# A change to a kernel

A Trainium2 kernel in Tile for eight cores. Each change is traced through the code before it is run; then its result is given, and at the end why.

## The inputs

From the reference program:

~~~python
D_MODEL = 1024
BATCH = 1
SEQ = 256
DEPTH = 2
MIX_WIDTH = D_MODEL
ATT_WIDTH = MIX_WIDTH // 2
FOURIER_WIDTH = MIX_WIDTH - ATT_WIDTH
N_HEADS = 8
HEAD_DIM = ATT_WIDTH // (2 * N_HEADS)
V_HEAD_DIM = 2 * HEAD_DIM
N_FGROUPS = 4
FGROUP_DIM = FOURIER_WIDTH // N_FGROUPS
IN_COLS = 3 * ATT_WIDTH + FOURIER_WIDTH
D_FF = ((8 * D_MODEL + 3 * 256 - 1) // (3 * 256)) * 256
Q_BLOCK = 128
LN_EPS = 1e-5
SUBLN_EPS = 1e-5
ALPHA = (2.0 * DEPTH) ** 0.25
BETA = (8.0 * DEPTH) ** -0.25
LAMBDA_STD = 0.1
DEPTH_2 = 1
N_ATTN_HEADS = 8
HEAD_DIM_2 = 64
ATTN_WIDTH = N_ATTN_HEADS * HEAD_DIM_2
N_CONV_GROUPS = 8
CONV_GROUP_DIM = 64
CONV_WIDTH = N_CONV_GROUPS * CONV_GROUP_DIM
CONV_KSIZE = 3
D_FF_2 = 2816
N_SUBLAYERS = 3
N_MOD = 3
EPS = 1e-6
FFN_RES_WEIGHT = 0.5
MIX_IN_WIDTH = 3 * CONV_WIDTH + 3 * ATTN_WIDTH + 2 * D_MODEL
_drawn_inputs = setup_float32
def setup_float32(seed=0):
    out = dict(first_inputs(seed))
    for name, value in second_inputs(seed + 1).items():
        if name != "x":
            out[name + "_2"] = value
    return out
def setup_float32(seed=0):
    import zlib
    import numpy as np
    out = dict(_drawn_inputs(seed))
    spreads = {}
    factors = {'ln_in_g': 4.515,
     'ln_in_b': 3.253,
     'lam_params': 4.548,
     'subln_g': 8.0,
     'b_f': 8.0,
     'ln1_g': 3.511,
     'ln1_b': 3.409,
     'ln2_g': 3.604,
     'ln2_b': 3.498,
     'norm1_g_2': 8.0,
     'norm2_g_2': 7.262,
     'b_merge_2': 8.0,
     'norm3_g_2': 64.0,
     'final_g_2': 7.961,
     'w_attn_out_2': 3.144}
    for name, (base, spread) in spreads.items():
        noise = np.random.default_rng([zlib.crc32(name.encode()), seed]).standard_normal(out[name].shape)
        drawn = base * np.exp(spread * noise) if base else spread * noise
        out[name] = __import__('jax').numpy.asarray(drawn.astype(out[name].dtype))
    for name, factor in factors.items():
        out[name] = (out[name] * factor).astype(out[name].dtype)
    return out
def setup_inputs():
    return {k: jnp.asarray(v).astype(jnp.bfloat16) for k, v in setup_float32(0).items()}
~~~

## The kernel

This version passes the check below. Parts that the changes do not touch are left out, as marked.

~~~python
import math
import numpy as np
import ml_dtypes
import concourse.bass as bass
from concourse import mybir
BF = mybir.dt.bfloat16
HF = mybir.dt.float16
F32 = mybir.dt.float32
I32 = mybir.dt.int32
ALU = mybir.AluOpType
ACT = mybir.ActivationFunctionType
AX = ("core_a", "core_b", "hbm")
ALPHA = 4.0 ** 0.25
NG = 2
N = 16
TG = 128
MF = [(0, 128), (128, 128), (224, 128)]
MAGIC = float(0x5F3759DF)
def input_shard_spec():
    return {
        "x": (None, AX, None),
        "w_f": (None, ("core_a", "core_b"), None, "hbm"),
# ... lines 23 to 33 left out
def _bf(a):
    return np.ascontiguousarray(np.asarray(a, np.float32).astype(ml_dtypes.bfloat16))
def _hf(a):
    return np.ascontiguousarray(np.asarray(a, np.float32).astype(np.float16))
def kernel(tc, ins, outs):
    nc = tc.nc
    out = outs[0]
    V, S, T, SY, GP = nc.vector, nc.scalar, nc.tensor, nc.sync, nc.gpsimd
    GROUPS = [list(range(8))]
# ... lines 43 to 65 left out
    with tc.sbuf_pool(name="w", bufs=1) as wp, tc.sbuf_pool(name="a", bufs=2) as ap, tc.sbuf_pool(name="a1", bufs=1) as a1, \
            tc.psum_pool(name="ps", bufs=1) as pp:
        def wt(shape, name, dt=BF):
            return wp.tile(shape, dt, name=name)
        def ps_mm(shape, dt=F32):
            return pp.tile(shape, dt, tag="mm", bufs=4, name="psmm")
        def ps_y(shape, dt=F32):
            return pp.tile(shape, dt, tag="y", bufs=2, name="psy")
        def ps_s(shape, dt=F32):
            return pp.tile(shape, dt, tag="s", bufs=2, name="pss")
        S.preload_act_table_set("natural_log_exp_and_others")
        xo = [ap.tile([N, 1024], BF, name=f"xo{j}", tag="part", bufs=2) for j in range(NG)]
        for j in range(NG):
            SY.dma_start(out=xo[j][:], in_=ins["x"][0, N * j:N * j + N, :])
        cb16 = wt([128, 2, 128], "cb16")
        S.dma_start(out=cb16[:], in_=cbm_d[:])
        identb, ones = cb16[:, 0], cb16[:, 1]
        prow0 = wt([16, 128], "prow0")
        for i, nm in enumerate(("ln_in_g", "ln_in_b")):
            S.dma_start(out=prow0[8 * i:8 * i + 8, :], in_=ins[nm][:].rearrange("(c p) -> c p", p=128))
        cm = wt([128, 9, 128], "cm", HF)
        ident, i32, i16, i64, iahi, ialo = (cm[:, k] for k in range(6))
        C128, S128, maskneg = cm[:, 6], cm[:, 7], cm[:, 8]
        eps5 = wt([128, 1], "eps5", F32)
# ... lines 90 to 109 left out
        def dyn(ap3, off, n):
            return ap3[:, :, bass.ds(pid * n + off, n)]
        def colsrc(t):
            return t.rearrange("(c p) f -> p c f", p=128)
        def q_load(dst, src, us):
            loads.append((dst, src, us))
        for l in range(2):
            wqk, wv, wu_ = wt([128, 8, 128], f"wqk{l}"), wt([128, 8, 64], f"wv{l}"), wt([128, 8, 128], f"wu{l}")
            win[l] = (wqk, wv, wu_)
            wo[l] = wt([128, 1024], f"wo{l}", HF)
        for i, l in enumerate((0, 1, "a")):
            wg[l] = [wt([128, 2, 352], f"wg{i}_{k}") for k in range(4)]
            wu[l] = [wt([128, 2, 352], f"wuu{i}_{k}") for k in range(4)]
            wdt = [wt([mf, 1024], f"wd{i}_{k}", HF if l in (0, 1) else BF) for k, (_, mf) in enumerate(MF)]
            wdz.append(wdt[2][0:32, :])
            wd[l] = [w[:] for w in wdt]
        wg["b"], wu["b"], wd["b"] = wg[0], wu[0], [w.bitcast(BF) for w in wd[0]]
        def load_win(l):
            src = colsrc(ins["w_in"][l])
            q_load(win[l][0][:, :, 0:64], lambda: dyn(src, 0, 64), 0.73)
            q_load(win[l][0][:, :, 64:128], lambda: dyn(src, 1024, 64), 0.73)
            q_load(win[l][1][:], lambda: dyn(src, 512, 64), 0.73)
            for c in (0, 4):
                q_load(win[l][2][:, c:c + 4], lambda c=c: src[:, c:c + 4, bass.ds((pid // 2) * 128 + 1536, 128)], 0.73)
        def load_wo(l):
            src = ins["w_o"][l]
            q_load(wo[l][0:64, :].bitcast(BF), lambda: src[bass.ds(pid * 64, 64), :], 0.4)
            q_load(wo[l][64:128, :].bitcast(BF), lambda: src[bass.ds(pid * 64 + 512, 64), :], 0.4)
        def load_ffn(l, gu, dn, extra=()):
            src = colsrc(gu)
            extra = list(extra)
            for k in range(4):
                q_load(wg[l][k][:], lambda k=k: src[:, 2 * k:2 * k + 2, bass.ds(pid * 352, 352)], 0.55)
                if extra:
                    q_prm(*extra.pop(0))
            for k in range(4):
                q_load(wu[l][k][:], lambda k=k: src[:, 2 * k:2 * k + 2, bass.ds(pid * 352 + 2816, 352)], 0.55)
                if extra:
                    q_prm(*extra.pop(0))
            for k, (m0, mf) in enumerate(MF):
                dst = wd[l][k].bitcast(BF) if l in (0, 1) else wd[l][k]
                p0 = 32 if k == 2 else 0
                q_load(dst[p0:128], lambda m0=m0 + p0, n=128 - p0: dn[m0:m0 + n, :], 0.75 if k < 2 else 0.6)
            for e in extra:
                q_prm(*e)
        cs = wt([128, 4, 256], "cs", HF)
        sd = wt([128, 2, 256], "sd", HF)
        wf = wt([128, 2, 64], "wf")
        lamr = wt([128, 2, 4, 32], "lamr")
        brow = wt([128, 128], "brow")
        crow = wt([128, 128], "crow")
        wada = [wt([128, 2, 1152], f"wada{k}") for k in range(4)]
        wmA = wt([128, 8, 128], "wmA")
        wmB = wt([128, 8, 128], "wmB")
        wmC = wt([128, 8, 128], "wmC")
        wmGa = wt([128, 8, 128], "wmGa")
        wmGb = wt([128, 8, 128], "wmGb")
        wca = wt([128, 8, 128], "wca")
        wout = wt([128, 1024], "wout")
        def q_prm(src, r0, n, c0=0, w=128):
            GP.dma_start(out=prow[r0:r0 + n, c0:c0 + w], in_=src)
        load_win(0)
        n_start = 3
        tail = loads[3:]
        del loads[3:]
        q_load(lamr[:], lambda: ins["lam_params"][:].partition_broadcast(128), 0.2)
        q_load(cm[:], lambda: cmat_d[:], 0.87)
        q_load(sd[:], lambda: csd_d[bass.ds(pid, 1)].rearrange("o p a f -> (o p) a f"), 0.4)
        load_wo(0)
        loads += tail
        q_load(wf[:], lambda: ins["w_f"][:].rearrange("l o c d -> c (l o) d"), 0.2)
        q_load(cs[:], lambda: cseq_d[:], 0.8)
        lc = "l (c p) -> (l c) p"
        load_ffn(0, ins["w_gu"][0], ins["w_down"][0])
        prms = [(ins["b_merge_2"][0], 112, 2), (ins["conv_w_2"][0], 114, 3, 0, 64)]
        for prm in ((ins["ln1_b"][:].rearrange(lc, p=128), 32, 16),
                    (ins["ln1_g"][:].rearrange(lc, p=128), 16, 16),
                    (ins["ln2_g"][:].rearrange(lc, p=128), 48, 16),
                    (ins["ln2_b"][:].rearrange(lc, p=128), 64, 16),
                    (ins["norm1_g_2"][0].rearrange("(c p) -> c p", p=128), 80, 8),
                    (ins["norm2_g_2"][0].rearrange("(c p) -> c p", p=128), 88, 8),
                    (ins["norm3_g_2"][0].rearrange("(c p) -> c p", p=128), 96, 8),
                    (ins["final_g_2"][:].rearrange("(c p) -> c p", p=128), 104, 8)):
            prms.append(prm)
        pick = wt([64, N], "pick", F32)
        q_load(pick[:], lambda: pick_d[:], 0.1)
        q_load(brow[0:72, :], lambda: ins["b_ada_2"][0].rearrange("(r p) -> r p", p=128), 0.1)
        q_load(crow[0:8, :], lambda: ins["c_2"][0].rearrange("(c p) -> c p", p=128), 0.1)
        load_wo(1)
        load_win(1)
        for k in range(4):
            for c in range(2):
                q_load(wada[k][:, c], lambda k=k, c=c: colsrc(ins["w_ada_2"][0])[:, 2 * k + c, :], 0.9)
        load_ffn(1, ins["w_gu"][1], ins["w_down"][1])
        load_ffn("a", ins["ffn1_w_gu_2"][0], ins["ffn1_w_down_2"][0])
        msrc = colsrc(ins["w_mix_in_2"][0])
        for dst, off, n in ((wmB[:, :, 0:64], 1536, 64), (wmC[:, :, 0:64], 2048, 64),
                            (wmB[:, :, 64:128], 2560, 64), (wmC[:, :, 64:128], 0, 64),
                            (wmA[:, :, 0:64], 512, 64), (wmA[:, :, 64:128], 1024, 64),
                            (wmGa[:], 3072, 128), (wmGb[:], 4096, 128)):
            q_load(dst, lambda off=off, n=n: dyn(msrc, off, n), 0.73 if n == 64 else 1.46)
        q_load(wca[0:64], lambda: ins["w_conv_out_2"][0].rearrange("(r p) d -> p r d", p=64), 0.73)
        q_load(wca[64:128], lambda: ins["w_attn_out_2"][0].rearrange("(r p) d -> p r d", p=64), 0.73)
        q_load(wout[:], lambda: ins["w_out_2"][0], 0.8)
        load_ffn("b", ins["ffn2_w_gu_2"][0], ins["ffn2_w_down_2"][0])
        state = {"i": 0}
        SYNC = mybir.DependencyInfo(mybir.DependencyClass.Sync, mybir.DependencyReason.DATA)
        def pump1(after=None):
            dst, src, us = loads[state["i"]]
            state["i"] += 1
            d = SY.dma_start(out=dst, in_=src())
            if after is not None:
                tc.add_manual_dep(d.ins, after.ins.name, SYNC, reason="pace loads")
            return us
        def pump(us, after=None):
            while us > 0 and state["i"] < len(loads):
                us -= pump1(after)
        def pump_to(n, after=None):
            while state["i"] < n:
                pump1(after)
        P = wt([128, 128], "P", F32)
        def pv(c0):
            return P[:, c0:c0 + 8]
        def bc(a):
            return a.unsqueeze(2).to_broadcast([128, 8, N])
        def bcn(a):
            return a.unsqueeze(1).to_broadcast([128, 8, N])
# ... lines 237 to 245 left out
        E = mybir.EngineType
        with tc.collective(replica_groups=GROUPS, shared_outs=shared, sems=48) as cc, \
                tc.manual_schedule(engines={E.PE, E.Activation, E.DVE, E.Pool, E.SP}):
            semi = iter(cc.sems)
            def gather(dst, src, pat):
                s = next(semi)
                inc = cc.remote_dma_broadcast_einops(dst, src, remote_sem=s, repeat=pat)
                cc.wait_inc(s, inc, acquire=[dst])
            def ag_x(i, j, xb):
                gather(Xb[i][:, :, j, :], xb.rearrange("p c n -> p (c n)"), "R p f -> S p R f")
            def ag_r(i, j, r):
                gather(Rr[i % 4][:, j], r, "R p n -> S p R n")
            def rows(i, j):
                return Rr[i % 4][:, j].rearrange("p s n -> p (s n)")
            def rs(i, j, part):
                s = next(semi)
                inc = cc.remote_dma_broadcast_einops(Rb[i][j][:], part, remote_sem=s,
                                                     rearrange="R p S f -> S p R f")
                cc.wait_inc(s, inc, acquire=[Rb[i][j][:]])
            def warm(n):
                ps = ps_mm([128, 512])
                for _ in range(n):
                    T.matmul(ps[:], lhsT=wz[:, 0:128], rhs=wz[:], start=True, stop=True)
            def sumres(res):
                ps = ps_s([128, 8, N])
                o = ps[:].rearrange("p c n -> p (c n)")
                hi, lo = (r.rearrange("p c n -> p (c n)") for r in res)
                T.matmul(o, lhsT=iahi, rhs=hi, start=True, stop=False, skip_group_check=True)
                T.matmul(o, lhsT=ialo, rhs=hi, start=False, stop=False, skip_group_check=True)
                T.matmul(o, lhsT=iahi, rhs=lo, start=False, stop=False, skip_group_check=True)
                return ps
            def sumr(i, j, st, ps=None):
                fresh = ps is None
                if fresh:
                    ps = ps_s([128, 8, N])
                o = ps[:].rearrange("p c n -> p (c n)")
                for r in range(8):
                    T.matmul(o, lhsT=st, rhs=Rb[i][j][:, r, :], start=(r == 0 and fresh), stop=(r == 7),
                             skip_group_check=True)
                return ps[:]
            def new_h():
                return ap.tile([128, 8, N], F32, name="h", bufs=6)
            def new_xb():
                return ap.tile([128, 8, N], HF, name="xb", bufs=6)
            def new_t():
                return ap.tile([128, 8, N], F32, name="hc", bufs=4)
            def tt(o, a, b, op):
                return V.tensor_tensor(o, a, b, op)
            def mean8(*srcs, tag=ps_mm):
                st = tag([128, len(srcs), N])
                for k, src in enumerate(srcs):
                    for c in range(8):
                        T.matmul(st[:, k, :], lhsT=ones, rhs=src[:, c], start=(c == 0), stop=(c == 7))
                return [st[:, k, :] for k in range(len(srcs))]
            def square(y):
                yb = ap.tile([128, 8, N], BF, name="yb1")
                S.activation(yb[:], y, ACT.Square)
                return yb
            def rinv(st, eps, k=0):
                n, w = st.shape
                r = ap.tile([n, w], F32, name="ln_r", bufs=4)
                S.activation(r[:], st, ACT.Ln, bias=eps[0:n, :])
                bias = {"bias": lnr[k][0:n, :]} if k else {}
                return r, S.activation(r[:], r[:], ACT.Exp, scale=-0.5, **bias)
            H = [None, None]
            def gpt(o, a, b, op):
                return GP.tensor_tensor(o, a, b, op)
            def split_h(j, t):
                hi, lo = new_xb(), new_xb()
                GP.tensor_copy(hi[:], t[:])
                gpt(lo[:], t[:], hi[:], ALU.subtract)
                H[j] = (hi[:], lo[:])
            b0b = wt([128, 8], "b0b")
            def ln_first(ys, pt, pumpB):
                g5, bb, bf = wt([128, 8], "g05", F32), b0b, wt([128, 8], "b0f", F32)
                ybs = []
                for j in range(NG):
                    yb = ap.tile([128, 8, N], BF, name="yb1")
# ... lines 324 to 330 left out
                for j in range(NG):
                    m = ap.tile([128, N], F32, name="ln_m")
# ... lines 333 to 348 left out
                    def post(j=j, t=t, r=r):
                        gpt(t[:], t[:], bcn(r[:]), ALU.mult)
                        gpt(t[:], t[:], bc(bf[:]), ALU.add)
                        split_h(j, t)
# ... lines 353 to 366 left out
                return lambda: posts
            def ln_hop(i, st, g, bcen, pumpB, seq, fill0=None, fill1=None, cen=None, mid=(None, None)):
                res = [sumres(h) for h in H]
                if cen is not None:
                    csum(("d", cen, 0), wd[cen][0], V)
                    for k in (1, 2):
                        csum(("d", cen, k), wd[cen][k])
                if fill0:
                    fill0()
                hs = [None, None]
                def head(j):
                    y = sumr(i, j, st, res[j])
                    xb = new_xb()
                    last = tt(xb[:], y, bc(g), ALU.mult)
                    ag_x(i + 1, j, xb[:])
                    if j == 1 and not seq:
                        pump(0.1, last)
                    if mid[j]:
                        mid[j]()
                    hs[j] = [xb, new_t(), y, square(y)]
                def keep(j):
                    tt(hs[j][1][:], hs[j][2], bc(g), ALU.mult)
                def tail(j):
                    xb, t, y, yb = hs[j]
                    st, mg = mean8(yb[:], xb[:])
                    r, last = rinv(st, eps5, 5)
                    ag_r(i + 1, j, r[:])
                    if j == 1:
                        pump(pumpB, last)
                    tt(t[:], t[:], bcn(mg), ALU.subtract)
                    def post():
                        gpt(t[:], t[:], bcn(r[:]), ALU.mult)
                        gpt(t[:], t[:], bc(bcen), ALU.add)
                        split_h(j, t)
                    posts.append(post)
                posts = []
                def finish():
                    tail(1)
                    return posts
                head(0)
                head(1)
                keep(0)
                keep(1)
                if fill1:
                    fill1()
                if cen is not None:
                    for k in range(3):
                        csub(("d", cen, k), wd[cen][k], V)
                tail(0)
                if seq:
                    return finish
                return finish()
            NB = 64
            def bias_mm(pb, cols, v):
                for k, (get, n) in cols:
                    for c in range(8):
                        T.matmul(pb[0:n, k, :], lhsT=get(c), rhs=v[:, c:c + 1].to_broadcast([128, NB]), start=(c == 0), stop=(c == 7))
            Bm = [wt([128, 3], f"Bm{l}", F32) for l in range(2)]
            bmix = [[], []]
            def mix_bias(l, k0, k1, v):
                pb = ps_mm([128, 3, NB])
                wqv, wk, wuu = win[l]
                bias_mm(pb, [(k, (lambda c, w=w: w[:, c, :], n)) for k, (w, n) in enumerate(((wk, 64), (wqv, 128), (wuu, 128)))][k0:k1], v)
                if k0 == 0:
                    bmix[l].append(lambda: [V.tensor_copy(Bm[l][0:64, 0:1], pb[0:64, 0:1, 0]),
                                            V.tensor_copy(Bm[l][:, 1:2], pb[:, 1:2, 0])])
                else:
                    bmix[l].append(lambda: V.tensor_copy(Bm[l][:, 2:3], pb[:, 2:3, 0]))
            pump_to(n_start)
            xt = [pp.tile([128, 8, N], BF, tag="s", bufs=2, name="pss") for _ in range(NG)]
# ... lines 437 to 443 left out
            AB = [ABt[:, l] for l in range(2)]
            neglam, subg = [wt([128, 1], f"nl{l}", F32) for l in range(2)], [wt([64, 1], f"sg{l}", F32) for l in range(2)]
            def prep_ab():
                p = ps_y([128, 2, 2, 64])
                for l in range(2):
                    T.matmul(p[:, l, 0], lhsT=C128, rhs=wf[:, l], start=True, stop=True)
                    T.matmul(p[:, l, 1], lhsT=S128, rhs=wf[:, l], start=True, stop=True)
                return lambda: S.copy(ABt[:], p[:].rearrange("p l a b -> p l (a b)"))
            le = wt([128, 4], "le", F32)
            def prep_lam():
                lp = wt([128, 2, 2, 32], "lp", F32)
                for l in range(2):
                    V.tensor_tensor(lp[:, l], lamr[:, l, 0::2], lamr[:, l, 1::2], ALU.mult)
                ls = wt([128, 4], "ls", F32)
                V.reduce_sum(ls[:], lp[:].rearrange("p l a d -> p (l a) d"), axis=mybir.AxisListType.X)
                S.activation(le[:], ls[:], ACT.Exp)
            def prep_lam2():
                for l in range(2):
                    li = 0.8 - 0.6 * math.exp(-0.3 * l)
                    V.scalar_tensor_tensor(neglam[l][:], le[:, 2 * l + 1:2 * l + 2], -li, le[:, 2 * l:2 * l + 1], ALU.add, ALU.subtract)
            PM = wt([128, 4], "PM", F32)
            def prep_pm():
                pt = ps_s([128, 4], BF)
                T.transpose(pt[:], prowM[:], cb16[0:4, 0, 0:4])
                V.tensor_copy(PM[:], pt[:])
                for l in range(2):
                    li = 0.8 - 0.6 * math.exp(-0.3 * l)
                    V.tensor_scalar(subg[l][:], PM[0:64, 2 + l:3 + l], 1.0 - li, None, ALU.mult)
# ... lines 472 to 474 left out
            def prep_p():
                pt = ps_mm([128, 128], BF)
                T.transpose(pt[:], prow[:], identb)
                def copies():
                    V.tensor_copy(P[:], pt[:])
                    V.tensor_copy(P16[:], P[:])
                    V.tensor_scalar(P5[:], P[:, 16:64], 2.0 ** -5, None, ALU.mult)
                return copies
            def prep_p2():
                pm = ps_y([128, 48])
                T.matmul(pm[:], lhsT=ones, rhs=P16[:, 32:80], start=True, stop=True)
                bm = wt([128, 6], "bm", F32)
                return lambda: prep_p3(pm, bm)
            def prep_p3(pm, bm):
                V.reduce_sum(bm[:], pm[:].rearrange("p (a c) -> p a c", c=8), axis=mybir.AxisListType.X)
                V.tensor_tensor(bcen[:].rearrange("p (a c) -> p a c", c=8), P[:, 32:80].rearrange("p (a c) -> p a c", c=8),
                                bm[:].unsqueeze(2).to_broadcast([128, 6, 8]), ALU.subtract)
            def center_sum(w, acc):
                b = w.bitcast(BF)
                S.activation(b, b, ACT.Identity, accum_out=acc)
            cacc = {}
            def csum(key, w, eng=None):
                n = w.shape[0]
                cacc[key] = wt([n, 1], f"cacc{len(cacc)}", F32)
                if eng is V:
                    V.reduce_sum(cacc[key][:], w.bitcast(BF), axis=mybir.AxisListType.X)
                else:
                    center_sum(w, cacc[key][:])
            def csub(key, w, eng):
                acc, b = cacc[key][:], w.bitcast(BF)
                if eng is S:
                    S.mul(acc, acc, -1.0 / 1024)
                    S.activation(w, b, ACT.Identity, bias=acc)
                elif eng is GP:
                    GP.tensor_scalar(acc, acc, 1.0 / 1024, None, ALU.mult)
                    GP.tensor_tensor(w, b, acc.to_broadcast([w.shape[0], 1024]), ALU.subtract)
                else:
                    V.tensor_scalar(acc, acc, 1.0 / 1024, None, ALU.mult)
                    V.tensor_scalar(w, b, acc, None, ALU.subtract)
            Bf = {}
            def ffn_bias_steps(l, v, half):
                w = (wg, wu)[half][l]
                pb = ps_mm([128, 3, NB])
                for m, (m0, mf) in enumerate(MF):
                    bias_mm(pb, [(m, (lambda c: w[c // 2][:, c % 2, m0:m0 + mf], mf))], v)
                    yield
                B = ap.tile([128, 3], F32, name=f"Bf{half}")
                V.tensor_copy(B[:], pb[:, :, 0])
                Bf[l, half] = B
                yield
            def ffn_bias(l, v, half):
                for _ in ffn_bias_steps(l, v, half):
                    pass
            def nat(a, j):
                return a.rearrange("p (s j n) -> p s j n", s=8, j=2)[:, :, j, :]
            def proj1(ps, w, X, ncol, j):
                for c in range(8):
                    m = T.matmul(nat(ps, j), lhsT=w[:, c, 0:ncol], rhs=X[:, :, j, c * N:(c + 1) * N],
                                 start=(c == 0), stop=(c == 7))
                return m
            BANKS = ((0, 3), (3, 6), (6, 8))
            def spin(o, n):
                for _ in range(n):
                    T.matmul(o, lhsT=wz[:, 0:o.shape[0]], rhs=wz[:, 0:o.shape[1]], start=True, stop=True, skip_group_check=True)
            def part_mm(srcs, ws, allocs, n=0):
                ys = [al([128, c1 - c0, TG]) for al, (c0, c1) in zip(allocs, BANKS)]
                last = len(srcs) - 1
                spin(ys[0][:].rearrange("p c t -> p (c t)"), n)
                for y, (c0, c1) in zip(ys, BANKS):
                    for m in range(len(srcs)):
                        for c in range(c0, c1):
                            T.matmul(y[:, c - c0, :], lhsT=ws[m][:, c * 128:(c + 1) * 128], rhs=srcs[m],
                                     start=(m == 0 and c == c0), stop=(m == last), skip_group_check=True)
                return ys
            def part_send(i, j, ys, cps=None):
                part = ap.tile([128, 8, 8, N], HF, name="part", tag="part", bufs=2)
                for y, (c0, c1), cp in zip(ys, BANKS, cps or (S.copy, V.tensor_copy, S.copy)):
                    last = cp(part[:, :, c0:c1, :], y[:].rearrange("p c (s n) -> p s c n", s=8))
                rs(i, j, part[:].rearrange("p s c n -> p s (c n)"))
                if j == 1:
                    pump(GAP.get(i, 0.0), last)
                return last
            GAP = {0: 0.1, 2: 0.1, 5: 0.1}
            YA, YB = (ps_y, ps_y, ps_s), (ps_mm, ps_mm, ps_mm)
            def ffn(i, l, fin=None, posts=()):
                X = Xb[i]
                lns = lnsc[1 if l == "b" else 0]
                bg = Bf[l, 0]
                def mms(ps, w, j):
                    for m, (m0, mf) in enumerate(MF):
                        for c in range(8):
                            T.matmul(ps[0:mf, m, :].rearrange("p (s n) -> p s n", s=8), lhsT=w[c // 2][:, c % 2, m0:m0 + mf],
                                     rhs=X[:, :, j, c * N:(c + 1) * N], start=(c == 0), stop=(c == 7))
                def scale_r(t, ps, j):
                    V.tensor_tensor(t[:], ps[:], rows(i, j).unsqueeze(1).to_broadcast([128, 3, TG]), ALU.mult)
                def silu1(g, j):
                    t = ap.tile([128, 3, TG], F32, name="tg")
                    gc = ap.tile([128, 3, TG], F32, name="gc")
                    scale_r(t, g, j)
                    for m in range(3):
                        V.tensor_scalar(gc[:, m], t[:, m], bg[:, m:m + 1], -40.0, ALU.add, ALU.max)
                    S.activation(t[:], gc[:], ACT.Exp, scale=-1.0)
                    S.activation(t[:], t[:], ACT.Ln, bias=one1[:])
                    S.activation(t[:], t[:], ACT.Exp, scale=-1.0, bias=lns[:])
                    return gc, t
                def silu2(gct):
                    gc, t = gct
                    for ms in (slice(0, 2), slice(2, 3)):
                        gpt(gc[:, ms], gc[:, ms], t[:, ms], ALU.mult)
                def glu(gct, u, j):
                    bu = Bf[l, 1]
                    gc, t = gct[0], ap.tile([128, 3, TG], F32, name="tu_")
                    act = ap.tile([128, 3, TG], HF, name="act")
                    scale_r(t, u, j)
                    if l == 0 and j == 0:
                        csub(("o", 1), wo[1][:], V)
                    for m in range(3):
                        V.scalar_tensor_tensor(act[:, m], t[:, m], bu[:, m:m + 1], gc[:, m], ALU.add, ALU.mult)
                    return [act[:, m, :] for m in range(3)]
                wdl = wd[l]
                gA = ps_mm([128, 3, TG])
                if l == 0:
                    csum(("o", 1), wo[1][:])
                    ada_act()
                for p in posts:
                    p()
                if l == 0:
                    gpt(ca[:], ct[:], bt[:, 72:80], ALU.mult)
                mms(gA, wg[l], 0)
                if fin:
                    for p in fin():
                        p()
                cA = silu1(gA, 0)
# ... lines 608 to 631 left out
            ct = wt([128, 8], "ct", F32)
            def ada_in():
                pt = ps_mm([128, 128], BF)
                T.transpose(pt[:, 0:72], brow[0:72, :], cb16[0:72, 0, 0:72])
                T.transpose(pt[:, 72:80], crow[0:8, :], cb16[0:8, 0, 0:8])
                S.copy(bt[:], pt[:, 0:80])
                V.tensor_scalar(ct[:], pt[:, 72:80], -40.0, None, ALU.max)
            def ada_act():
                S.activation(ct[:], ct[:], ACT.Exp, scale=-1.0)
                S.activation(ct[:], ct[:], ACT.Ln, bias=one1[:])
                S.activation(ct[:], ct[:], ACT.Exp, scale=-1.0)
            def ada_mm(ms):
                pm = ps_mm([128, len(ms), NB])
                for k, m in enumerate(ms):
                    for c in range(8):
                        T.matmul(pm[:, k, :], lhsT=wada[c // 2][:, c % 2, m * 128:(m + 1) * 128],
                                 rhs=ca[:, c:c + 1].to_broadcast([128, NB]), start=(c == 0), stop=(c == 7))
                return lambda: V.tensor_copy(mo[:, ms[0]:ms[-1] + 1], pm[:, :, 0])
            def ada_out():
                V.tensor_tensor(mod[:].rearrange("p a c -> p (a c)"), Ab[:].rearrange("p r m -> p (r m)"), bt[:, 0:72], ALU.add)
                V.tensor_copy(sh16[:], mod[:, 0::3])
                V.scalar_tensor_tensor(Gm[0][:], mod[:, 1], 1.0, pv(80), ALU.add, ALU.mult)
            def ada_out2():
                for k in (1, 2):
                    V.scalar_tensor_tensor(Gm[k][:], mod[:, 3 * k + 1], 1.0, pv(80 + 8 * k), ALU.add, ALU.mult)
                for k in range(3):
                    V.tensor_scalar(Gs[k][:], Gm[k + 1][:] if k < 2 else pv(104), 2.0 ** -8, None, ALU.mult)
                for k in range(3):
                    V.tensor_tensor(gG[k][:], gatem[k], Gs[k][:], ALU.mult)
            def mix1(hop, l, fin):
                bm = Bm[l]
                X = Xb[hop]
# ... lines 664 to 666 left out
                qT = a1.tile([64, 256], HF, name="qT")
                kT = a1.tile([64, 256], HF, name="kT")
                vT = a1.tile([128, 256], HF, name="vT")
                uT = a1.tile([128, 256], HF, name="uT")
                tk, tq, tu = (a1.tile([n, 256], F32, name=f"t{k}") for k, n in (("k", 64), ("q", 128), ("u", 128)))
                qscale = -(32.0 ** -0.5)
                def scaled(t, ps, j):
                    V.tensor_tensor(nat(t[:], j), nat(ps[:], j), Rr[hop % 4][0:t.shape[0], j], ALU.mult)
# ... lines 675 to 677 left out
                for j in range(NG):
                    proj1(pk[:], wk, X, 64, j)
                    if j == 0:
                        posts = fin()
                    proj1(pqv[:], wqv, X, 128, j)
                    if l == 1:
# ... lines 684 to 698 left out
                for qb in range(2):
                    for cp in range(2):
                        T.matmul(pss[qb][cp][:], lhsT=ident, rhs=sd[:, qb, :], start=True, stop=False,
                                 skip_group_check=True)
                if l == 1:
                    gpt(vT[64:128, :], tq[64:128], bm[64:128, 1:2].to_broadcast([64, 256]), ALU.add)
                else:
                    acc2 = [wt([128, 1], f"acc2{k}", F32) for k in range(2)]
                    wob = wo[0][:].bitcast(BF)
                    S.activation(wob[:, 0:512], wob[:, 0:512], ACT.Identity, accum_out=acc2[0][:])
                for p in posts:
                    p()
                for qb in range(2):
                    for cp in range(2):
                        T.matmul(pss[qb][cp][:], lhsT=qT[32 * cp:32 * cp + 32, qb * 128:(qb + 1) * 128],
                                 rhs=kT[32 * cp:32 * cp + 32, :], start=False, stop=True, skip_group_check=True)
                if l == 0:
                    for j in range(NG):
                        proj1(pu[:], wuu, X, 128, j)
                    mix_bias(0, 2, 3, b0b)
                mx = a1.tile([128, 4], F32, name="mx")
                sm = a1.tile([128, 4], F32, name="sm")
                e = a1.tile([128, 2, 2, 256], HF, name="e", tag="u1")
                D = a1.tile([128, 4, 128], HF, name="D", tag="u2")
                rr = a1.tile([128, 4], F32, name="rr")
# ... lines 724 to 733 left out
                aT = a1.tile([128, 2, 2, 128], HF, name="aT", tag="u3")
                v = a1.tile([128, 2, 64], HF, name="v")
                uab = a1.tile([128, 2, 128], HF, name="uab")
                def pvt_mm(pvt=None):
                    pvt = pvt or ps_mm([128, 2, 64], HF)
                    for tb in range(2):
                        T.transpose(pvt[:, tb, :], vT[64:128, tb * 128:(tb + 1) * 128], cm[64:128, 0, 64:128])
                    return pvt
                def pf_mm():
                    pf = ps_y([128, 2, 128])
                    for tb in range(2):
                        T.matmul(pf[:, tb, :], lhsT=uT[:, tb * 128:(tb + 1) * 128], rhs=AB[l], start=True, stop=True)
                    return pf
                def pf2_mm():
                    pf2 = ps_y([128, 256])
                    k = 0
                    for ab in range(2):
                        for tb in range(2):
                            T.matmul(pf2[64:128, :], lhsT=uab[:, tb, ab * 64:(ab + 1) * 64], rhs=cs[:, 2 * ab + tb, :],
                                     start=(k == 0), stop=(k == 3))
                            k += 1
                    return pf2
                def pa_mm(pa, qb):
                    for kb in range(2):
                        for cp in range(2):
                            T.matmul(pa[:, kb, :], lhsT=e[:, qb, cp, kb * 128:(kb + 1) * 128],
                                     rhs=D[:, 2 * qb + cp, :], start=(cp == 0), stop=(cp == 1))
                def dscale(eng, k):
                    if k % 2:
                        V.tensor_scalar(D[:, k, :], ident, rr[:, k:k + 1], neglam[l][:], ALU.mult, ALU.mult)
                    elif eng is V:
                        V.tensor_scalar(D[:, k, :], ident, rr[:, k:k + 1], None, ALU.mult)
                    else:
                        S.mul(D[:, k, :], ident, rr[:, k:k + 1])
# ... lines 768 to 814 left out
                af = a1.tile([128, 256], HF, name="af")
                osq = a1.tile([64, 256], BF, name="osq")
                orr = a1.tile([64, 256], F32, name="orr")
# ... lines 818 to 823 left out
                pst = ps_s([64, 256])
                T.matmul(pst[:], lhsT=cb16[0:64, 1, 0:64], rhs=osq[:], start=True, stop=True)
                if l == 0:
                    pf2 = pf2_mm()
# ... lines 828 to 836 left out
                    S.activation(af[64:128, :], pf2[64:128, :], ACT.Identity, bias=PM[64:128, l:l + 1])
                else:
                    adac3()
                    gather(Ab[:], mo[:], "R p f -> S p R f")
                ysA = part_mm([nat(af[:], 0)], [wo[l][:]], YA, 4 if l == 0 else 0)
                part_send(hop, 0, ysA)
                ysB = part_mm([nat(af[:], 1)], [wo[l][:]], YB)
                part_send(hop, 1, ysB)
            def ln_bias(l, half):
                ffn_bias(l, P16[:, 32 + 8 * l:40 + 8 * l], half)
            p3 = []
            mix1(0, 0, fin)
            posts = ln_hop(0, ident, P5[:, 0:8], bcen[:, 0:8], 6.0, False, lambda: [p3.append(prep_p2()), ln_bias(0, 0)], lambda: [ln_bias(0, 1), p3[0](), ada_in()], cen=0)
            ffn(1, 0, posts=posts)
            fin = ln_hop(1, i32, P5[:, 32:40], bcen[:, 32:40], 9.0, True, None, mid=(lambda: mix_bias(1, 0, 2, P16[:, 64:72]), lambda: mix_bias(1, 2, 3, P16[:, 64:72])))
            mix1(2, 1, fin)
            posts = ln_hop(2, ident, P5[:, 8:16], bcen[:, 8:16], 6.8, False, lambda: ln_bias(1, 0), lambda: ln_bias(1, 1), cen=1)
            ada_out()
            ffn(3, 1, posts=posts)
            HG = [None, None]
            def ln_rms_hop(i):
                res = [sumres(h) for h in H]
                ada_out2()
                gGl, bGl = wt([128, 8], "gGl", F32), wt([128, 8], "bGl", F32)
                tt(gGl[:], pv(56), Gm[0][:], ALU.mult)
# ... lines 862 to 866 left out
                def first(j):
                    y = sumr(i, j, i32, res[j])
                    next(bsu)
                    yb = square(y)
                    t, t2 = new_t(), new_t()
                    tt(t[:], y, bc(gGl[:]), ALU.mult)
                    tt(t2[:], y, bc(pv(56)), ALU.mult)
                    c[j] = dict(t=t, t2=t2, r=rinv(mean8(yb[:], tag=ps_y)[0], eps5)[0])
                def tr(j, k):
                    tt(c[j][k][:], c[j][k][:], bcn(c[j]["r"][:]), ALU.mult)
                def send(j):
                    xb = new_xb()
                    tt(xb[:], c[j]["t"][:], bc(bGl[:]), ALU.add)
                    ag_x(i + 1, j, xb[:])
                def hval(j):
                    h = new_h()
                    tt(h[:], c[j]["t2"][:], bc(pv(72)), ALU.add)
                    H[j] = h[:]
                    c[j]["q"] = square(h[:])
                def second(j):
                    r2, last = rinv(mean8(c[j]["q"][:], tag=ps_y)[0], eps6)
                    ag_r(i + 1, j, r2[:])
                    if j == 1:
                        pump(5.6, last)
                    def post():
                        HG[j] = new_h()
                        gpt(HG[j][:], H[j], bc(Gs[0][:]), ALU.mult)
                    posts.append(post)
                posts = []
                first(0)
                tr(0, "t")
                send(0)
                first(1)
                tr(0, "t2")
                tr(1, "t")
                hval(0)
# ... lines 903 to 910 left out
                def finish():
                    second(1)
                    return posts
                return finish
            fin = ln_rms_hop(3)
            def rms_hop(i, st, k, pumpB, seq, fill0=None, fill1=None):
                if fill0:
                    fill0()
                hs = [None, None]
                def head(j):
                    ps = sumr(i, j, st)
                    t, xb, h = new_t(), new_xb(), new_h()
                    tt(t[:], ps, bc(gG[k - 1][:]), ALU.mult)
                    tt(xb[:], t[:], HG[j][:], ALU.add)
                    ag_x(i + 1, j, xb[:])
                    t = new_t()
                    tt(t[:], ps, bc(gatem[k - 1]), ALU.mult)
                    tt(h[:], t[:], H[j], ALU.add)
                    H[j] = h[:]
                    if j == 0:
                        hs[0] = square(h[:])
                def tail(j):
                    r, last = rinv(mean8(hs[j][:])[0], eps6, 8)
                    if j == 0:
                        hs[1] = square(H[1])
                    ag_r(i + 1, j, r[:])
                    if j == 1:
                        pump(pumpB, last)
                    h = H[j]
                    def post():
                        HG[j] = new_h()
                        gpt(HG[j][:], h, bc(Gs[k][:]), ALU.mult)
                    posts.append(post)
                posts = []
                def finish():
                    tail(1)
                    return posts
                head(0)
                head(1)
                if fill1:
                    fill1()
                tail(0)
                if seq:
                    return finish
                return finish()
            ffn(4, "a", fin=fin)
            Bm2 = wt([128, 5], "Bm2", F32)
            def mixer_bias(ks):
                pb = ps_mm([128, 5, NB])
                ws = (wmC, wmB, wmA, wmGa, wmGb)
                bias_mm(pb, [(k, (lambda c, w=ws[k]: w[:, c, :], 128)) for k in ks], sh16[:, 1])
                if ks[0] == 0:
                    V.tensor_copy(Bm2[:, 0:3], pb[:, 0:3, 0])
                else:
                    V.tensor_tensor(Bm2[:, 3:5], pb[:, 3:5, 0], P[:, 112:114], ALU.add)
            fin = rms_hop(4, i16, 1, 6.5, True, lambda: [mixer_bias((0, 1, 2)), mixer_bias((3, 4))])
            X = Xb[5]
            pz = [ps_y([128, 128]), ps_y([128, 256])]
            T.matmul(pz[0][:], lhsT=ident, rhs=maskneg, start=True, stop=False, skip_group_check=True)
            T.matmul(pz[1][:, 128:256], lhsT=ident, rhs=maskneg, start=True, stop=False, skip_group_check=True)
            pqv, pkc, pcc = ps_mm([128, 256]), ps_mm([128, 256]), ps_mm([128, 256])
            tk, tq, tc_ = (a1.tile([128, 256], F32, name=f"t{k}") for k in ("k2", "q", "u"))
            qT = a1.tile([64, 256], HF, name="qT")
            kT = a1.tile([64, 256], HF, name="kT")
            for j in range(NG):
                proj1(pkc[:], wmC, X, 128, j)
                if j == 0:
                    posts = fin()
                proj1(pqv[:], wmB, X, 128, j)
                proj1(pcc[:], wmA, X, 128, j)
# ... lines 981 to 986 left out
            vT = a1.tile([128, 256], HF, name="vT")
            T.matmul(pz[1][:], lhsT=qT[:, 128:256], rhs=kT[:, :], start=False, stop=True, skip_group_check=True)
            T.matmul(pz[0][:], lhsT=qT[:, 0:128], rhs=kT[:, 0:128], start=False, stop=True, skip_group_check=True)
            V.tensor_scalar(vT[64:128, :], tq[64:128], Bm2[64:128, 1:2], None, ALU.add)
            cx = a1.tile([64, 256], F32, name="cx", tag="u2")
            S.activation(cx[:], tc_[64:128], ACT.Identity, bias=Bm2[64:128, 2:3])
            z0 = a1.tile([128, 128], F32, name="z0", tag="u0")
            z1 = a1.tile([128, 256], F32, name="z1")
            P0_ = a1.tile([128, 129], F32, name="Pp0")
            P1_ = a1.tile([128, 257], F32, name="Pp1", tag="u1")
            zz = a1.tile([128, 256], F32, name="zz", tag="u3")
# ... lines 998 to 1007 left out
            vp = ap.tile([64, 258], F32, name="vp", bufs=1)
            GP.memset(vp[:, 0:2], 0.0)
            for p in posts:
                p()
            V.scalar_tensor_tensor(vp[:, 2:258], tc_[0:64], Bm2[0:64, 2:3], cx[:], ALU.add, ALU.mult)
            cb = ap.tile([64, 256], F32, name="cb", bufs=1)
            S.activation(cb[:], tk[64:128], ACT.Identity, bias=Bm2[64:128, 0:1])
            yc = ap.tile([64, 256], F32, name="yc", bufs=1)
            V.tensor_scalar(yc[:], vp[:, 0:256], P[0:64, 114:115], None, ALU.mult)
            for z, p, q, n in zs:
                V.tensor_tensor_scan(q[:, 0:n][:, ::-1], z[:][:, ::-1], zz[:, 0:n], 0.0, ALU.add, ALU.add)
            for z, p, q, n in zs:
                S.activation(q[:], q[:], ACT.Exp, scale=-1.0)
            af = a1.tile([128, 256], HF, name="af")
            aa = ap.tile([128, 384], HF, name="aa", bufs=1)
            y2 = a1.tile([64, 256], F32, name="y2", tag="orr")
            def tap(o, k):
                gpt(o[:], vp[:, k:k + 256], P[0:64, 114 + k:115 + k].to_broadcast([64, 256]), ALU.mult)
            tap(y2, 1)
            gpt(yc[:], yc[:], y2[:], ALU.add)
            tap(y2, 2)
            gpt(yc[:], yc[:], y2[:], ALU.add)
            gpt(af[0:64, :], yc[:], cb[:], ALU.mult)
            gather(Mb[0:64], af[0:64, :], "R p f -> S p R f")
            sg = [ap.tile([128, 256], F32, name=f"sgm{k}", bufs=1) for k in range(2)]
            pgs = [ps_s([128, 256]) for _ in range(2)]
            for k, w in enumerate((wmGa, wmGb)):
                for j in range(NG):
                    proj1(pgs[k][:], w, X, 128, j)
            def gate_scale(k):
                for j in range(NG):
                    V.tensor_tensor(nat(sg[k][:], j), nat(pgs[k][:], j), Rr[5 % 4][:, j], ALU.mult)
            def gate_clamp(k):
                V.tensor_scalar(sg[k][:], sg[k][:], Bm2[:, 3 + k:4 + k], -40.0, ALU.add, ALU.max)
# ... lines 1042 to 1048 left out
            v = a1.tile([128, 2, 64], HF, name="v")
            S.copy(v[:], pvt[:])
            warm(3)
            pat1, pat0 = ps_mm([128, 256], HF), ps_mm([128, 128], HF)
            aT2 = ap.tile([128, 384], HF, name="aT2", bufs=1)
            for b in (1, 2):
                T.transpose(pat1[:, (b - 1) * 128:b * 128], aa[:, b * 128:(b + 1) * 128], ident)
            T.transpose(pat0[:], aa[:, 0:128], ident)
            V.tensor_copy(aT2[:, 128:384], pat1[:])
            S.copy(aT2[:, 0:128], pat0[:])
            S.activation(sg[0][:], sg[0][:], ACT.Exp, scale=-1.0)
            po = ps_mm([128, 256])
            T.matmul(po[64:128, 128:256], lhsT=v[:, 0, :], rhs=aT2[:, 128:256], start=True, stop=False)
            T.matmul(po[64:128, 128:256], lhsT=v[:, 1, :], rhs=aT2[:, 256:384], start=False, stop=True)
            T.matmul(po[64:128, 0:128], lhsT=v[:, 0, :], rhs=aT2[:, 0:128], start=True, stop=True)
            S.copy(af[64:128, :], po[64:128, :])
            gather(Mb[64:128], af[64:128, :], "R p f -> S p R f")
            warm(7)
            gate_scale(1)
            gate_clamp(1)
            S.activation(sg[0][:], sg[0][:], ACT.Ln, bias=one1[:])
            last = S.activation(sg[1][:], sg[1][:], ACT.Exp, scale=-1.0)
            S.activation(sg[0][:], sg[0][:], ACT.Exp, scale=-1.0)
            S.activation(sg[1][:], sg[1][:], ACT.Ln, bias=one1[:])
            S.activation(sg[1][:], sg[1][:], ACT.Exp, scale=-1.0)
            pump(2.5, last)
            def branch(k, p0, j):
                py = ps_mm([128, 8, N])
                for r in range(8):
                    T.matmul(py[:], lhsT=wca[p0:p0 + 64, r, :], rhs=nat(Mb[p0:p0 + 64, r, :], j), start=(r == 0), stop=(r == 7))
                mt = ap.tile([128, 8, N], F32, name=f"m{k}")
                V.tensor_tensor(mt[:], nat(sg[k][:], j), py[:], ALU.mult)
                return mt
            mbs = [branch(0, 0, j) for j in range(NG)]
            mgs = []
            for j in range(NG):
                ma = branch(1, 64, j)
                mg = ap.tile([128, 8, N], HF, name="mg")
                V.tensor_tensor(mg[:], ma[:], mbs[j][:], ALU.add)
                mgs.append(mg)
            for j in range(NG):
                ys = part_mm([mgs[j][:]], [wout[:]], YA if j == 0 else YB, 3 if j == 0 else 0)
                part_send(5, j, ys)
            posts = rms_hop(5, ident, 2, 6.0, False, lambda: ffn_bias("b", sh16[:, 2], 0), lambda: ffn_bias("b", sh16[:, 2], 1))
            ffn(6, "b", posts=posts)
            def final(j):
                ps = sumr(6, j, i64)
                t, h, xf = new_t(), new_h(), ap.tile([128, N, 4, 2], HF, name="xf")
# ... lines 1097 to 1107 left out
                vc, junk = ap.tile([64, 1], F32, name="vcol"), ap.tile([64, N], F32, name="junk")
# ... lines 1109 to 1113 left out
                r = ap.tile([64, 1], F32, name="rcol")
# ... lines 1115 to 1117 left out
                ot = ap.tile([64, 256], BF, name="ot")
# ... lines 1119 to 1127 left out
~~~

## The check

Each version is built for the chip and then run in the instruction-level simulator with its race detector on. The run must end, and the outputs must be finite and agree with the reference within bounds. A version can fail by a data race, a semaphore race, a deadlock, NaN or inf, wrong values, a read of memory that it has not written, or a refusal by the build. The simulator fills memory that was never written with NaN and refuses most reads of bytes that still belong to an earlier tile. Tile gives a tile its slot at its first write; tiles of one tag take their slots in the order in which the code first writes them, while other ready work may be reordered; a deadlock over slots is found when the kernel is built.

## Change 1, to the kernel above

~~~diff
--- before.py
+++ after.py
@@ -158,7 +158,7 @@
         lamr = wt([128, 2, 4, 32], "lamr")
         brow = wt([128, 128], "brow")
         crow = wt([128, 128], "crow")
-        wada = [wt([128, 2, 1152], f"wada{k}") for k in range(4)]
+        wada = [wt([128, 8, 384], f"wada{k}") for k in range(3)]
         wmA = wt([128, 8, 128], "wmA")
         wmB = wt([128, 8, 128], "wmB")
         wmC = wt([128, 8, 128], "wmC")
@@ -197,9 +197,9 @@
         q_load(crow[0:8, :], lambda: ins["c_2"][0].rearrange("(c p) -> c p", p=128), 0.1)
         load_wo(1)
         load_win(1)
-        for k in range(4):
-            for c in range(2):
-                q_load(wada[k][:, c], lambda k=k, c=c: colsrc(ins["w_ada_2"][0])[:, 2 * k + c, :], 0.9)
+        for k in range(3):
+            for c in (0, 4):
+                q_load(wada[k][:, c:c + 4], lambda k=k, c=c: colsrc(ins["w_ada_2"][0])[:, c:c + 4, k * 384:k * 384 + 384], 1.2)
         load_ffn(1, ins["w_gu"][1], ins["w_down"][1])
         load_ffn("a", ins["ffn1_w_gu_2"][0], ins["ffn1_w_down_2"][0])
         msrc = colsrc(ins["w_mix_in_2"][0])
@@ -644,7 +644,7 @@
                 pm = ps_mm([128, len(ms), NB])
                 for k, m in enumerate(ms):
                     for c in range(8):
-                        T.matmul(pm[:, k, :], lhsT=wada[c // 2][:, c % 2, m * 128:(m + 1) * 128],
+                        T.matmul(pm[:, k, :], lhsT=wada[m // 3][:, c, m % 3 * 128:m % 3 * 128 + 128],
                                  rhs=ca[:, c:c + 1].to_broadcast([128, NB]), start=(c == 0), stop=(c == 7))
                 return lambda: V.tensor_copy(mo[:, ms[0]:ms[-1] + 1], pm[:, :, 0])
             def ada_out():
@@ -846,7 +846,7 @@
                 ffn_bias(l, P16[:, 32 + 8 * l:40 + 8 * l], half)
             p3 = []
             mix1(0, 0, fin)
-            posts = ln_hop(0, ident, P5[:, 0:8], bcen[:, 0:8], 6.0, False, lambda: [p3.append(prep_p2()), ln_bias(0, 0)], lambda: [ln_bias(0, 1), p3[0](), ada_in()], cen=0)
+            posts = ln_hop(0, ident, P5[:, 0:8], bcen[:, 0:8], 5.7, False, lambda: [p3.append(prep_p2()), ln_bias(0, 0)], lambda: [ln_bias(0, 1), p3[0](), ada_in()], cen=0)
             ffn(1, 0, posts=posts)
             fin = ln_hop(1, i32, P5[:, 32:40], bcen[:, 32:40], 9.0, True, None, mid=(lambda: mix_bias(1, 0, 2, P16[:, 64:72]), lambda: mix_bias(1, 2, 3, P16[:, 64:72])))
             mix1(2, 1, fin)
@@ -887,7 +887,7 @@
                     r2, last = rinv(mean8(c[j]["q"][:], tag=ps_y)[0], eps6)
                     ag_r(i + 1, j, r2[:])
                     if j == 1:
-                        pump(5.6, last)
+                        pump(4.3, last)
                     def post():
                         HG[j] = new_h()
                         gpt(HG[j][:], H[j], bc(Gs[0][:]), ALU.mult)
@@ -949,6 +949,8 @@
                 head(1)
                 if fill1:
                     fill1()
+                if seq:
+                    warm(2)
                 tail(0)
                 if seq:
                     return finish
@@ -963,7 +965,7 @@
                     V.tensor_copy(Bm2[:, 0:3], pb[:, 0:3, 0])
                 else:
                     V.tensor_tensor(Bm2[:, 3:5], pb[:, 3:5, 0], P[:, 112:114], ALU.add)
-            fin = rms_hop(4, i16, 1, 6.5, True, lambda: [mixer_bias((0, 1, 2)), mixer_bias((3, 4))])
+            fin = rms_hop(4, i16, 1, 6.5, True, lambda: mixer_bias((0, 1, 2)))
             X = Xb[5]
             pz = [ps_y([128, 128]), ps_y([128, 256])]
             T.matmul(pz[0][:], lhsT=ident, rhs=maskneg, start=True, stop=False, skip_group_check=True)
@@ -1020,6 +1022,7 @@
                 S.activation(q[:], q[:], ACT.Exp, scale=-1.0)
             af = a1.tile([128, 256], HF, name="af")
             aa = ap.tile([128, 384], HF, name="aa", bufs=1)
+            mixer_bias((3, 4))
             y2 = a1.tile([64, 256], F32, name="y2", tag="orr")
             def tap(o, k):
                 gpt(o[:], vp[:, k:k + 256], P[0:64, 114 + k:115 + k].to_broadcast([64, 256]), ALU.mult)
~~~

### Trace

1. The diff, in order.
   - `wada`: four [128, 2, 1152] tiles become three [128, 8, 384].
   - `wada` loads: eight of 0.9 become six of 1.2, so every later load index falls by 2.
   - `ada_mm`: the `lhsT` index changes.
   - `ln_hop(0)`: `pumpB` goes from 6.0 to 5.7.
   - `ln_rms_hop`: `pump(5.6, last)` becomes `pump(4.3, last)`.
   - `rms_hop`: gains `warm(2)` when `seq`, one PSUM tile of tag "mm".
   - Hop 4 `fill0`: loses `mixer_bias((3, 4))`.
   - `mixer_bias((3, 4))` now runs after `aa` is created: one "mm" tile, reads `wmGa`, `wmGb`, writes `Bm2[:, 3:5]`.

2. `wada` space. Before: 4 x 2 x 1152 x 2 = 18432 bytes per partition. After: 3 x 8 x 384 x 2 = 18432. There is no growth.

3. Do the new loads cover what `ada_mm` reads? The trips are k=0: c 0..3, c 4..7, columns 0..383; k=1: columns 384..767; k=2: columns 768..1151. The old source row was 1152 wide, so the end is exact. The lambda binds `k=k, c=c`. Readers: m=0 takes tile 0, columns 0..127; m=4 takes tile 1, 128..255, global 512..639; m=8 takes tile 2, 256..383, global 1024..1151. Each equals `m*128..m*128+127`, with c as the row chunk as before. Destination and source are both [128, 4, 384], with the partition in dim 0 as the Trainium skill's SBUF page demands. The values are unchanged.

4. The load queue. With `manual_schedule`, a weight read that precedes its load in code order meets unwritten memory if nothing wrote those bytes before. Does any weight arrive too late? New indices: 0-2 first loads, 3-11 small ones, 12-22 ffn 0, 23-25 `pick`/`brow`/`crow`, 26-27 `wo[1]`, 28-32 `win[1]`, 33-38 `wada`, 39-49 ffn 1 (wd 47-49), 50-60 ffn "a", 61-66 `wmB`/`wmC`/`wmA`, 67 `wmGa`, 68 `wmGb`, 69-70 `wca`, 71 `wout`, 72-82 ffn "b".

5. The pumps of `ln_first`, and any in other left-out lines, are not visible. Let s be the queue index after the 0.1 pump in `head(1)` of hop 0; nothing before that changed. In the passing code, `ln_hop(2)` with `cen=1` calls `csum` on all three `wd[1]` before its own pumps, so old index 52 must be reached by then. If the printed pumps are the only ones, old s=28 gives: 6.0 takes 28-32 (3.65) and three of 0.9, to 36; 9.0 takes 36-40 (4.5), eight of 0.55, one wd, to 50; the `GAP[2]` pump makes 51, too few. Old s=29 gives 37, then 51, then 52. So s is at least 29.

6. The new queue with s=29. 5.7 - 4 x 0.73 = 2.78; three of 1.2 leave it at -0.82: index 36. `ln_hop(1)` pumps 9.0 in `fin()`: 36-38 leave 5.4, 39-46 leave 1.0, 47 leaves 0.25, 48 ends it: index 49. `part_send(2, 1)` issues 49: index 50. All of `wd[1]` is issued before `csum`, with nothing to spare.

7. Is another s worse? s=30: 5.7 - 2.19 = 3.51, three loads, again 36, so 50 at the end. s=31: 4.24 takes four, index 37; then 9.0 - 2.4 - 4.4 - 2.1 = 0.1 takes one more: 51, then 52. s=33: five `wada` loads, 38, and further ahead. No start the old code allows falls short.

8. `wada` itself: `ada_mm` is called in left-out lines; `adac3()` in `mix1` for l=1 is visible, after `posts = fin()`. The 9.0 pump there passes 38 in every case above. `mix_bias(1, ...)` in hop 1 needs 28-32, which the 5.7 pump covers since 36 is reached.

9. Hop 2 from index 50: the 0.1 pump makes 51. 6.8 takes 51-57 (3.85), 58-60 (2.1), leaving 0.85; 61 leaves 0.12; 62 follows: 63. All of ffn "a" is issued before hop 3's bias steps. From 52 (s=31), the same count ends at 64.

10. Hop 3 with 4.3 from 63: 63-66 take 2.92, leaving 1.38; 67 ends it: 68. So `wmGb` (68) is not issued, where the old 5.6 reached it. Hop 4's `fill0` now calls only `mixer_bias((0, 1, 2))`, reading `wmC`, `wmB`, `wmA` (61-66): all issued. Had `(3, 4)` stayed there it would have read unwritten bytes; the removed call closes that.

11. Hop 4's 6.5 is pumped by `tail(1)` inside `posts = fin()` at j == 0 of the projection loop. From 68: 1.46, 0.73, 0.73, 0.8 leave 2.78; six of 0.55 follow: 78. Hence `wmGb`, `wca` and `wout` are issued in code ahead of the moved `mixer_bias((3, 4))`, of `pgs` and of `branch`.

12. Ffn "b": `pump(2.5, last)` from 78 takes 78, 79, 80, 81: index 82. `part_send(5, 1)` issues 82. All eleven precede `rms_hop(5)`, whose fills read `wg`/`wu` of "b". These overwrite the ffn 0 tiles, whose readers ended in hop 1.

13. The moved call's data. Who reads `Bm2[:, 3:5]` first? `gate_clamp(k)`, defined after the new call, so every use follows it. Printed readers before it take columns 0:1, 1:2 and 2:3 only. `sh16` comes from `ada_out`, and `P` was filled earlier. `V.tensor_tensor` takes one PSUM input `pb[:, 3:5, 0]` and one SBUF input, fp32 to SBUF: legal for VectorE. Only columns 3 and 4 of `pb` are written and only they are read. Group k=4 starts after k=3 ends, so the cleared bits of the bank, a hazard on the skill's PSUM page, cost nothing.

14. "mm" slots, four. The visible order is now: `pb` for 0-2 (slot 0), `warm` (1), mean of tail 0 (2), `pkc` (3), mean of tail 1 (0), `pqv` (1), `pcc` (2). `warm` stands where the second `pb` stood, so up to `pcc` the positions are the old ones. `warm` has no reader and frees after its two matmuls; its [128, 512] fp32 is 2 KiB, one bank. `wz` already serves `warm(3)`.

15. Can the late `pb` block forever? If nothing unseen comes between, it takes the slot of the mean of tail 1, which is released before `pkc`'s. `rinv` reads that mean inside `fin()`, and `tk` comes from `pkc` and is read by `S.activation(cb[:], tk[64:128], ...)` ahead of it, so both evacuations precede it in code. Its own evacuation on VectorE follows the scans, which rest on earlier work. If a left-out `pvt` took that slot first, `pb` would fall on `pkc`'s. Later tiles wait for earlier code, so no cycle appears.

16. Neighbours. On PE the new matmuls sit between the `pz` products and the `pgs` projections; these use tags "y" and "s", other banks. No remote gather or its semaphore draw `next(semi)` is moved or added.

17. Weighing: no fault follows from the printed lines. The riskiest accesses are the `csum` reads of `wd[1][2]`, reached exactly by the `GAP` pump of hop 2, and the read of `wmGb`, closed by `pump(pumpB, last)` with 6.5 inside `fin()`. The residual doubt lies in unseen pumps. The forecast is a pass.

Verdict before the run: it passes the check (chance of passing: 90 in 100).

### Result

The version passed the check.

## Why change 1 passed

A near version read memory that it had not written, or went out of bounds:

~~~text
concourse.bass_interp.WorkerFailure: Worker process crashed during simulation: 1 (exit code 1), 3 (exit code 1), 4 (exit code 1), 5 (exit code 1), 6 (exit code 1), 7 (exit code 1), 8 (exit code 1)
Worker 1 raised RuntimeError: Attempt to read data for sbuf tensor wmGb_193 (id: 75) accessed memory that's uninitialized
(The other workers' errors are in this exception's `raised`, and on stderr.)
~~~

From that version to this one:

~~~diff
--- before.py
+++ after.py
@@ -966,5 +966,5 @@
                 else:
                     V.tensor_tensor(Bm2[:, 3:5], pb[:, 3:5, 0], P[:, 112:114], ALU.add)
-            fin = rms_hop(4, i16, 1, 6.5, True, lambda: [mixer_bias((0, 1, 2)), mixer_bias((3, 4))])
+            fin = rms_hop(4, i16, 1, 6.5, True, lambda: mixer_bias((0, 1, 2)))
             X = Xb[5]
             pz = [ps_y([128, 128]), ps_y([128, 256])]
@@ -1023,4 +1023,5 @@
             af = a1.tile([128, 256], HF, name="af")
             aa = ap.tile([128, 384], HF, name="aa", bufs=1)
+            mixer_bias((3, 4))
             y2 = a1.tile([64, 256], F32, name="y2", tag="orr")
             def tap(o, k):
~~~

The place most easily broken is the first read of `wmGb`. Loads are issued in queue order by `pump`, and under `manual_schedule` a weight read placed ahead of its load in the code meets unwritten memory if nothing wrote those bytes before. In the new queue `wmGa` is load 67 and `wmGb` load 68. By the printed pumps, from a start of 29 or 30, hop 2 leaves the index at 63. `pump(4.3, last)` in `ln_rms_hop` then issues 63 to 66 (2.92), leaving 1.38, and 67 (1.46) ends it. The index is 68 and `wmGb` is still waiting. The original budget of 5.6 would have left 1.22 after 67 and issued 68.

The near version kept `mixer_bias((3, 4))` in hop 4's `fill0`, ahead of that hop's own pump. The message names `wmGb_193` as uninitialized. `wmGa`, read just before it for k=3, is not the one refused, which agrees with the count.

The version here calls `mixer_bias((3, 4))` after `aa` is created. By then `posts = fin()` has run `tail(1)`, whose `pump(pumpB, last)` with 6.5 starts at 68 and issues `wmGb` first. `fill0` now reads only `wmC`, `wmB` and `wmA`, loads 61 to 66. The deciding rule, that a read must follow its load in the code, comes from the code and the message.

On a chip. No chip run of this version is shown, and a pass in the simulator leaves that open.

The trace in hindsight. The forecast was right. Steps 10 and 11 decided it: they put the index at 68 before hop 4, said that the call left in `fill0` "would have read unwritten bytes", and found `wmGb` issued by the 6.5 pump before the moved call. The near run shows just that. 

Steps 5 to 7 rested on left-out pumps of `ln_first`. The run narrows this: a start of 31 or more would reach 69 before hop 4 and issue `wmGb`, so, if only the printed pumps exist, the start was 29 or 30. Steps 8 and 15 also leaned on left-out lines. The pass settles for the simulator that the `wada` and `wd[1]` loads came in time and that the "mm" slots did not block.

To carry over. When a change cuts a load-pacing budget or regroups queued loads, recount the queue index at every weight read placed before the next pump, and check that a moved reader falls after the pump that issues its load.
